# A change to a kernel

A Trainium2 kernel in raw Bass. Each change is traced through the code before it is run; then its result is given, and at the end why.

## The inputs

From the reference program:

~~~python
D_MODEL = 1024
BATCH = 1
SEQ = 256
DEPTH = 1
N_HEADS_ATTN = 8
HEAD_DIM = 64
ATTN_WIDTH = N_HEADS_ATTN * HEAD_DIM
IDX_HEADS = 8
IDX_DIM = 32
TOPK_MAX = 256
Q_BLOCK = 128
CONV_WIDTH = D_MODEL - ATTN_WIDTH
CONV_GROUPS = 8
CONV_K = 3
MIX_WIDTH = ATTN_WIDTH + CONV_WIDTH
ROPE_THETA = 500000.0
ROPE_DIM = HEAD_DIM // 4
D_FF = ((-(-8 * D_MODEL // 3)) + 255) // 256 * 256
DEEPNORM_ALPHA = (2.0 * DEPTH) ** 0.25
DEEPNORM_BETA = (8.0 * DEPTH) ** -0.25
EPS = 1e-5
NEG_INF = -1e30
IN_SPLITS = (ATTN_WIDTH, HEAD_DIM, HEAD_DIM, IDX_HEADS * IDX_DIM, IDX_DIM, IDX_HEADS,
             CONV_WIDTH, CONV_WIDTH, CONV_WIDTH)
IN_COLS = sum(IN_SPLITS)
DEPTH_2 = 2
N_MIXERS = 4
N_PER_MIXER = tuple((DEPTH_2 - m + N_MIXERS - 1) // N_MIXERS for m in range(N_MIXERS))
PLE_DIM = 256
ROPE_THETA_2 = 10000.0
EPS_2 = 1e-6
D_FF_2 = (-((-8 * D_MODEL) // 3) + 255) // 256 * 256
GLA_HEADS = 4
GLA_DK = D_MODEL // 2
GLA_DV = D_MODEL
GLA_HK = GLA_DK // GLA_HEADS
def setup_inputs(seed=0):
    out = dict(first_inputs(seed))
    for name, value in second_inputs(seed + 1).items():
        if name != "x":
            out[name + "_2"] = value
    return out
def setup_inputs(seed=0):
    import zlib
    import numpy as np
    out = dict(_drawn_inputs(seed))
    spreads = {}
    factors = {'ple_norm_2': 5.684,
     'gla_b_gate_f_2': 8.0,
     'gla_b_gate_b_2': 8.0,
     'diff_g_q_2': 3.644,
     'diff_g_k_2': 3.703,
     'diff_lam_q1_2': 2.864,
     'diff_lam_k1_2': 5.567,
     'diff_lam_k2_2': 6.176,
     'diff_g_sub_2': 2.796}
    for name, (base, spread) in spreads.items():
        noise = np.random.default_rng([zlib.crc32(name.encode()), seed]).standard_normal(out[name].shape)
        drawn = base * np.exp(spread * noise) if base else spread * noise
        out[name] = jnp.asarray(drawn.astype(out[name].dtype))
    for name, factor in factors.items():
        out[name] = (out[name] * factor).astype(out[name].dtype)
    return out
~~~

## The kernel

This version passes the check below. Parts that the changes do not touch are left out, as marked.

~~~python
from contextlib import ExitStack
import numpy as np
import concourse.bass as bass
from concourse import mybir
F32 = mybir.dt.float32
F32R = mybir.dt.float32r
ALU = mybir.AluOpType
ACT = mybir.ActivationFunctionType
AX = mybir.AxisListType.X
P = 128
T = 256
D = 1024
KT = D // P
# ... lines 14 to 16 left out
HD = 64
# ... lines 18 to 32 left out
ROWS_A = [("b_ada", 48), ("ln1_g", 8), ("ln1_b", 8), ("ln2_g", 8), ("ln2_b", 8),
          ("attn_norm_g", 4), ("conv_norm_g", 4), ("conv_w", 12)]
ROWS_B = [("norm_mix_2", 16), ("norm_ffn_2", 16), ("ple_norm_2", 16), ("gla_b_gate_f_2", 4),
# ... lines 36 to 38 left out
    at, n = {}, 0
    for name, k in rows:
        at[name] = n
        n += k
    return at, n
COL_A, NA = column_of(ROWS_A)
COL_B, NB = column_of(ROWS_B)
CONSTS = [("ident", P), ("blk", P), ("rot_q", P), ("rot_i", P), ("rot_d", P), ("cos_q", T), ("sin_q", T),
          ("cos_i", T), ("sin_i", T), ("cos_d", T), ("sin_d", T), ("causal", 3 * P), ("gla_mask", 2 * P)]
COL_C, NC = column_of(CONSTS)
def shape_constants():
# ... lines 50 to 104 left out
        ph.s0, ph.j0, ph.tile0, ph.used0 = len(slabs), used["split"] // 4, tile, used[ph.by]
        if ph.slot is None:
            ph.slot = 1 - slot
        ph.landed, ph.free = [], []
# ... lines 109 to 119 left out
        ph.next = next((q for q in phases[n + 1:] if q.split), None) if ph.ahead else None
    return phases
PHASES = plan()
PH = {ph.name: ph for ph in PHASES}
# ... lines 124 to 149 left out
class Steps:
    def __init__(self, eng, own):
        self.eng, self.own, self.n = eng, own, {}
    def seen(self, sem, k=1):
        self.n[sem.name] = self.n.get(sem.name, 0) + k
    def next(self, sem, k=1):
        self.seen(sem, k)
        self.eng.wait_ge(sem, self.n[sem.name])
    def again(self, sem=None, less=0):
        sem = sem or self.own
        wait(self.eng, sem, self.n.get(sem.name, 0) - less)
    def did(self, ins, sem=None):
        sem = sem or self.own
        self.seen(sem)
        ins.then_inc(sem, 1)
    def link(self, ins, sem=None):
        self.did(ins, sem)
        self.again(sem)
class Banks:
# ... lines 169 to 173 left out
    def claim(self, b, sem):
        self.settle(b)
        self.n[sem.name] = self.n.get(sem.name, 0) + 1
        self.last[b.name] = (sem, self.n[sem.name])
        return self.n[sem.name]
# ... lines 179 to 181 left out
def build(nc, a, out, stop=None):
    ctx = ExitStack()
    with ctx:
# ... lines 185 to 199 left out
        const = sb("const", NC)
        ones = sb("ones", P)
        cols_a, cols_b = sb("cols_a", NA), sb("cols_b", NB)
        mod = sb("mod", 48)
        fold = sb("fold", 48)
        c_act = sb("c_act", 8)
# ... lines 206 to 215 left out
        res = sb("res", KT * T)
        om = sb("om", KT * T)
        ohi, olo = sb("ohi", KT * T, F32R), sb("olo", KT * T, F32R)
# ... lines 219 to 221 left out
        rstd = sb("rstd", T + 2)
        work = sb("work", 2048)
        acthi, actlo = sb("acthi", FT * T, F32R), sb("actlo", FT * T, F32R)
        U = place["acthi"]
        xin, pin = sb("xin", 2048, at=place["work"]), sb("pin", 1024, at=U)
        rows_a, rows_b, rows_c = (sb(f"rows_{n}", P, at=U + 1024 + P * i) for i, n in enumerate("abc"))
        early = [sb(f"early{i}", SLAB, at=U + 1408 + SLAB * i) for i in range(2)]
        sq, pp = sb("sq", 2048, at=U), sb("pp", 2048, at=U + 4096)
# ... lines 230 to 253 left out
        O = place["om"]
# ... lines 255 to 262 left out
        d_t1, d_t2 = sb("d_t1", 512, at=U + 10240), sb("d_t2", 512, at=U + 10752)
        d_nsq = sb("d_nsq", 2048, at=U)
        o_tok = sb("o_tok", 2048, at=O)
        G = [ctx.enter_context(nc.psum_tensor(f"gemm{i}", [P, 512], F32)) for i in range(4)]
        X = [ctx.enter_context(nc.psum_tensor(f"aux{i}", [P, 512], F32)) for i in range(4)]
        def sem(name):
# ... lines 269 to 274 stand in the diff
        hi_ready, lo_ready = sem("hi_ready"), sem("lo_ready")
        scaled_by_c, pool_summed, dve_summed = sem("scaled_by_c"), sem("pool_summed"), sem("dve_summed")
        z_done = sem("z_done")
        tile_done = sem("tile_done")
        dve_read = sem("dve_read")
        act_step, dve_step, pool_step = sem("act_step"), sem("dve_step"), sem("pool_step")
        setup_t, c_ready_t, c_ready, p_in = sem("setup_t"), sem("c_ready_t"), sem("c_ready"), sem("p_in")
        lam_sum, lam_exp = sem("lam_sum"), sem("lam_exp")
        om_ready, ohi_ready, olo_ready = sem("om_ready"), sem("ohi_ready"), sem("olo_ready")
        sq_ready, stat_done, sd_ready = sem("sq_ready"), sem("stat_done"), sem("sd_ready")
        squares_summed = sem("squares_summed")
        mean_done, mean_ready, centered, normed, res_ready = (
            sem("mean_done"), sem("mean_ready"), sem("centered"), sem("normed"), sem("res_ready"))
# ... lines 288 to 313 left out
        def C(name, n=P):
            return const[:, COL_C[name]:COL_C[name] + n]
        def A(name, t=0, n=1):
            return cols_a[:, COL_A[name] + t:COL_A[name] + t + n]
        def B(name, t=0, n=1):
            return cols_b[:, COL_B[name] + t:COL_B[name] + t + n]
        def tl(buf, t, n=1, w=T):
            if isinstance(t, int):
                return buf[:, t * w:(t + n) * w]
            return buf[:, bass.ds(t * w, n * w)]
        def bc(ap, n):
            w = ap.shape[1]
            return ap.rearrange("p (r n) -> p r n", r=1).to_broadcast([P, n, w])
        def v3(ap, n):
            return ap.rearrange("p (r n) -> p r n", r=n)
# ... lines 329 to 366 left out
        sources = {
# ... lines 368 to 371 left out
            "gate_up0": gate_up(a["w_gate"][0], 0, a["w_up"][0], 0), "down0": down(a["w_down"][0]),
            "gla_z": z_slab,
            "gla_q": columns(gla_in, 0), "gla_k": columns(gla_in, 512), "gla_v": columns(gla_in, 1024),
# ... lines 375 to 384 left out
        def on(name):
            return stop is None or PH[name].s0 < PH[stop].s0
# ... lines 387 to 401 left out
        def _(sp):
            sp.dma_start(rows_c[0:KT, :], a["c"][0].rearrange("(r n) -> r n", n=P)).then_inc(c_in, 16)
            sp.dma_start(ident, a["shape_constants"][:, 0:P]).then_inc(c_in, 16)
            for ph in PHASES:
# ... lines 406 to 409 left out
                if not ph.ring:
                    i = int(ph.name[3:]) - 2
                    for dst, src in sources[ph.name](0, early[i]):
                        sp.dma_start(dst, src).then_inc(early_in[i], 16)
                    continue
                def load(at, ph=ph):
                    slot = (ph.slot + at.parity) % 2
                    if ph.free[0 if at.it is not None else at.i] is not None:
                        by = {f[0] for f in (ph.free[1:] if at.it is not None else [ph.free[at.i]])}
                        assert len(by) == 1
                        done = reader_done[by.pop()]
                        sp.wait_ge(done, at.of([f[1] if f else 0 for f in ph.free]))
                    for dst, src in sources[ph.name](at.i, slot):
# ... lines 423 to 428 stand in the diff
                    sp.wait_ge(out_read, 2 * (tt + 1))
                    sp.dma_start(out[0, tt * P:(tt + 1) * P, :], tl(o_tok, tt, w=D)).then_inc(stored, 16)
                sp.wait_ge(stored, 16 * TT)
        @block.gpsimd
        def _(pool):
# ... lines 434 to 437 left out
            def rope_cosines(r):
                src, tiles, cos = ((2, (0, 1), "cos_q"), (4, (2, 3), "cos_q"), (8, (4, 7), None), (8, (5, 6), "cos_i"))[r]
                pool.wait_ge(rope_src, src)
                if r == 0:
                    pool.wait_ge(const_in, 16)
                if cos:
                    me.did(pool.tensor_tensor(v3(tl(rope_out, tiles[0], 2), 2), v3(tl(rope_in, tiles[0], 2), 2),
                                              bc(C(cos, T), 2), ALU.mult), rope_cos)
# ... lines 446 to 451 stand in the diff
            POOL_ROPES = {4: (2, 3)}
            def sum_slab(i):
                ph = PH[f"ada{i}"]
                w = raw[ph.slot]
                me.next(scaled_by_c)
                me.link(pool.tensor_tensor(w[:, 0:2048], w[:, 0:2048], w[:, 2048:4096], ALU.add))
                me.link(pool.tensor_tensor(w[:, 0:1024], w[:, 0:1024], w[:, 1024:2048], ALU.add))
                wait(pool, mod_done, half_free(i))
                pool.wait_ge(olo_ready, KT)
                me.did(pool.tensor_tensor(tl(macc, mod_half(i), w=512), w[:, 0:512], w[:, 512:1024], ALU.add), pool_summed)
            for i in POOL_SLABS:
                ph = PH[f"ada{i}"]
                if on(ph.name):
                    by, count = ph.free[0]
# ... lines 466 to 472 left out
            def ffn(k):
                ph = PH[f"gate_up{k}"]
                n0 = FT * k
                def body(at):
                    for j in range(2):
# ... lines 478 to 483 left out
                        if not (isinstance(t, int) and t == 0):
                            wait(pool, acthi_ready, n)
                            pool.tensor_tensor(tl(actlo, t - 1), tl(prod, 1 - j), tl(acthi, t - 1).bitcast(F32),
                                               ALU.subtract).then_inc(actlo_ready, 1)
                rounds(pool, ph, body)
                wait(pool, acthi_ready, n0 + FT)
                pool.tensor_tensor(tl(actlo, FT - 1), tl(prod, 1), tl(acthi, FT - 1).bitcast(F32),
                                   ALU.subtract).then_inc(actlo_ready, 1)
            SQ_BEFORE = {"gla_z": 4 + 4 + 4, "gate_up1": GH, "gate_up2": 4}
            def skip_squares(name):
                me.seen(sq_ready, SQ_BEFORE[name])
            def sum_squares():
                me.next(sq_ready, 2)
                me.did(pool.tensor_tensor(sq_sum[:, :], tl(sq, 0), tl(sq, 1), ALU.add))
                for t in range(2, KT):
                    me.next(sq_ready)
                    me.again()
                    ins = pool.tensor_tensor(sq_sum[:, :], sq_sum[:, :], tl(sq, t), ALU.add)
                    me.did(ins) if t < KT - 1 else me.did(ins, squares_summed)
            def ple(k):
                for t in range(KT):
                    me.next(ple_sig)
                    if t == 0:
                        me.next(pp_ready, KT)
# ... lines 508 to 516 stand in the diff
                for d in range(2):
                    me.link(pool.memset(seg[d][:, :], 1.0))
                    edge = 0 if d == 0 else CH - 1
                    me.did(pool.memset(v3(seg[d][:, :], 16)[:, :, edge:edge + 1], 0.0), seg_ready)
            if on("gla_r"):
                for d in range(2):
# ... lines 523 to 538 left out
            if on("diff_v"):
                for r in range(8):
# ... lines 541 to 544 left out
                    me.did(pool.tensor_tensor(v3(d_t1[:, :], 2), v3(tl(buf, t, 2), 2), bc(C("cos_d", T), 2),
                                              ALU.mult), qk_cos)
            if on("gate_up2"):
                skip_squares("gate_up2")
                sum_squares()
                ffn(2)
            if on("ple_proj2"):
                sum_squares()
                ple(2)
# ... lines 554 to 564 stand in the diff
                    ap = a[name]
                    flat_ap = ap.rearrange(" ".join("abc"[:len(ap.shape)]) + " -> (" + " ".join("abc"[:len(ap.shape)]) + ")")
                    act.dma_start(rows[n:n + k, :], flat_ap.rearrange("(r n) -> r n", n=P)).then_inc(params_in, 16)
                    n += k
            for n, name in enumerate(("diff_lam_q1_2", "diff_lam_k1_2", "diff_lam_q2_2", "diff_lam_k2_2")):
# ... lines 570 to 575 stand in the diff
                if q == 0:
                    act.wait_ge(landed[slot], at.of(ph.landed))
                act.activation(whi[hslot][:, q * w:(q + 1) * w], raw[slot][:, q * w:(q + 1) * w],
                               ACT.Copy).then_inc(hi_ready, 1)
            def ahead(ph, at, q):
                nxt = follow(ph, at)
                if nxt is None or not on(nxt[0].name):
                    return
                if q == 0:
                    wait(act, tile_done, at.lin(ph.tile0, ph.tiles))
                split(*nxt, q)
            def prep(order=range(KT), free=None, squares=False, then=None):
                if free:
                    wait(act, tile_done, free)
                for t in order:
                    me.next(om_ready)
                    me.did(act.activation(tl(ohi, t), tl(om, t), ACT.Copy), ohi_ready)
                    if then:
                        then(t)
                    if squares:
                        me.did(act.activation(tl(sq, t), tl(res, t), ACT.Square), sq_ready)
            def root(bank, n, scale, e, dst, done=stat_done, ready=sd_ready):
                me.next(done)
                me.link(act.activation(dst, bank[:, 0:n], ACT.Ln, bias=eps[:, e:e + 1], scale=scale))
                me.did(act.activation(dst, dst, ACT.Exp, scale=-0.5), ready)
            def roots(pairs, scale, e, done=stat_done, ready=sd_ready):
                for bank, dst in pairs:
                    me.next(done)
                    me.did(act.activation(dst, bank[:, :], ACT.Ln, bias=eps[:, e:e + 1], scale=scale))
                me.again()
                for bank, dst in pairs:
                    me.did(act.activation(dst, dst, ACT.Exp, scale=-0.5), ready)
            def group_root(groups, src, buf, scale, e, banks, then=None):
                for n, g in enumerate(groups):
                    me.next(mixed_ready, 2)
                    me.did(act.activation(tl(buf, 2 * g, 2), tl(src, 2 * g, 2), ACT.Square), sq_ready)
                if then:
                    then()
                roots([(banks[n], tl(buf, 2 * g, 2)) for n, g in enumerate(groups)], scale, e)
            act.wait_ge(set_zero, 3)
# ... lines 616 to 622 stand in the diff
                def one(ph, at, t):
                    wait(act, tile_done, at.lin(ph.tile0 + t + 1, ph.tiles))
                    bank, n = bank_of(ph, at, t)
                    kw = {"scale": scale_of(t)} if scale_of else {}
                    me.did(act.activation(dst_of(at, t), bank[:, 0:n], ACT.Copy, **kw), sem_)
                return one
            def gemm(name, one=None, after=None):
                if not on(name):
                    return
                ph = PH[name]
                def body(at):
                    for t in range(ph.tiles):
                        for q in quarters(ph, t):
                            ahead(ph, at, q)
                        if one:
                            one(ph, at, t)
                        if after:
                            after(at, t)
                rounds(act, ph, body)
            def scale_by_c(i):
                ph = PH[f"ada{i}"]
                act.wait_ge(side_in, 16 * (POOL_SLABS.index(i) + 1))
                for k in range(KT):
                    w = raw[ph.slot][:, 512 * k:512 * (k + 1)]
                    ins = act.activation(w, w, ACT.Copy, scale=c_act[:, k:k + 1])
                me.did(ins, scaled_by_c)
            gemm("in_q", evac(lambda at, t: tl(rope_in, t), rope_src))
# ... lines 650 to 666 left out
            if on("ada11"):
                group_root((2, 3), mixed, mix_sq, 1.0 / HD, 0, X[0:2])
                prep(order=(4, 5, 6, 7), free=PH["in_gb"].tile0 + 4)
                scale_by_c(7)
                for i in range(NH + 1):
                    if i < NH:
                        me.next(max_ready)
                        for qt, (c0, n) in enumerate(((0, P), (P, 2 * P))):
                            ap = logit[:, 384 * (i % 2) + c0:384 * (i % 2) + c0 + n]
                            ins = act.activation(ap, ap, ACT.Exp, bias=neg_max[:, 2 * (i % 2) + qt:2 * (i % 2) + qt + 1],
                                                 accum_out=sums[:, 2 * (i % 2) + qt:2 * (i % 2) + qt + 1])
                        me.did(ins, exp_done)
                    if i >= 1:
# ... lines 680 to 682 left out
                        me.did(act.activation(tl(prob_t, (i - 1) % 2, w=384), G[2 + (i - 1) % 2][:, 0:384],
                                              ACT.Copy), pt_ready)
            if on("out0"):
                group_root((0, 1), mixed, mix_sq, 1.0 / HD, 0, X[0:2],
                           lambda: [split(PH["out0"], At(0), q) for q in range(4)])
                prep(order=(0, 1, 2, 3))
            gemm("out0")
            def layer_norm(n, squares):
                for t in range(0, KT, 2):
                    me.next(centered)
# ... lines 693 to 702 stand in the diff
                n0 = FT * k
                def high(n, t, j):
                    wait(act, prod_done, n + 1)
                    act.activation(tl(acthi, t), tl(prod, j), ACT.Copy).then_inc(acthi_ready, 1)
                def after(at, t):
                    if t % 2 == 0:
# ... lines 709 to 713 left out
                    act.activation(tl(sg, j), tl(gt, j), ACT.Silu).then_inc(silu_done, 1)
                    if not (isinstance(m, int) and m == 0):
                        high(n - 1, m - 1, 1 - j)
                gemm(f"gate_up{k}", after=after)
# ... lines 718 to 722 left out
            if on("gla_z"):
                layer_norm(1, True)
                root(X[0], T + 2, 1.0 / D, 1, rstd[:, :])
            gemm("gla_q")
            gemm("gla_k")
            if on("gla_v"):
                for d in range(2):
                    act.wait_ge(la_read, 2 * d + 2)
                    me.link(act.activation(g_b[d][:, :], g_la[d][:, :], ACT.Abs))
                    me.link(act.activation(g_b[d][:, :], g_b[d][:, :], ACT.Exp, scale=-1.0))
                    me.did(act.activation(g_b[d][:, :], g_b[d][:, :], ACT.Ln, bias=ones[:, 0:1]), lg_ready)
            def v_dst(buf):
                return lambda at, t: buf[:, t * D + at.i * 512:t * D + at.i * 512 + 512]
            v_scale = lambda t: rstd[:, T + t:T + t + 1]
            if on("gla_v"):
                act.wait_ge(z_ready, 1)
            ph = PH["gla_v"]
            v_evac = evac(v_dst(g_v), v_ready, v_scale)
            def gla_after(at, t):
                if at.i == 1 and t == 0:
                    for d in range(2):
                        me.next(b_ready)
                        me.did(act.activation(g_la[d][:, :], g_b[d][:, :], ACT.Exp, scale=1.0 / TAU), grow_ready)
                        me.did(act.activation(g_ke[d][:, :], g_b[d][:, :], ACT.Exp, scale=-1.0 / TAU), grow_ready)
                if at.i == 1 and t == 1:
                    for d in range(2):
                        me.next(dist_ready)
                        me.did(act.activation(g_b[d][:, :], g_b[d][:, :], ACT.Exp, scale=1.0 / TAU), fall_ready)
# ... lines 751 to 768 left out
            def ple(k):
# ... lines 770 to 774 left out
                def after(at, t):
# ... lines 776 to 786 left out
            for base, name in ((0, "diff_q"), (4, "diff_k")):
                def after(at, t, base=base):
# ... lines 789 to 802 left out
            if on("out2"):
                for i in range(NH + 1):
                    if i < NH:
                        me.next(max_ready)
                        for c in range(2):
                            for qt in range(2):
# ... lines 809 to 811 left out
                                ins = act.activation(tl(d_p, 4 * (i % 2) + 2 * c + qt),
                                                     G[2 * (i % 2) + c][:, qt * T:(qt + 1) * T], ACT.Exp,
                                                     bias=neg_max[:, n:n + 1], scale=HD ** -0.5,
# ... lines 815 to 829 left out
        def _(dve):
            me = Steps(dve, dve_step)
            def low(ph, at, q):
# ... lines 833 to 835 left out
                dve.tensor_tensor(wlo[hslot][:, q * w:(q + 1) * w], raw[slot][:, q * w:(q + 1) * w],
                                  whi[hslot][:, q * w:(q + 1) * w].bitcast(F32), ALU.subtract).then_inc(lo_ready, 1)
            def gemm(name, one=None, after=None):
                if not on(name):
                    return
                ph = PH[name]
                def body(at):
                    for t in range(ph.tiles):
                        nxt = follow(ph, at)
                        if nxt is not None and on(nxt[0].name):
                            for q in quarters(ph, t):
                                low(*nxt, q)
                        if one:
                            wait(dve, tile_done, at.lin(ph.tile0 + t + 1, ph.tiles))
                            one(at, t, bank_of(ph, at, t)[0])
                        if after:
                            after(at, t)
                rounds(dve, ph, body)
            def prep(make, order=range(KT), free=None):
                if free:
                    wait(dve, tile_done, free)
                def rest(t):
                    me.next(ohi_ready)
                    me.did(dve.tensor_tensor(tl(olo, t), tl(om, t), tl(ohi, t).bitcast(F32), ALU.subtract), olo_ready)
                last = None
                for t in order:
                    me.did(make(t), om_ready)
                    if last is not None:
                        rest(last)
                    last = t
                rest(last)
            def modulate(i):
                ph = PH[f"ada{i}"]
                if ph.ring:
                    src, came = raw[ph.slot], (landed[ph.slot], ph.landed[0])
                else:
                    src, came = early[i - 2], (early_in[i - 2], 16)
# ... lines 873 to 875 left out
                me.link(dve.tensor_scalar(acc, src[:, 0:512], c_act[:, 0:1], None, ALU.mult))
                for k in range(1, KT - 1):
                    me.link(dve.scalar_tensor_tensor(acc, src[:, 512 * k:512 * (k + 1)], c_act[:, k:k + 1], acc,
                                                     ALU.mult, ALU.add))
                k = KT - 1
                me.did(dve.scalar_tensor_tensor(acc, src[:, 512 * k:512 * (k + 1)], c_act[:, k:k + 1], acc,
                                                ALU.mult, ALU.add), dve_summed)
            dve.wait_ge(set_zero, 3)
# ... lines 884 to 906 stand in the diff
                bank = G[2 + layer]
                me.link(dve.tensor_copy(tl(p_hi, layer, w=512), bank[:, :]))
                me.did(dve.tensor_tensor(tl(p_lo, layer, w=512), bank[:, :], tl(p_hi, layer, w=512).bitcast(F32),
                                         ALU.subtract), dve_read)
            me.did(dve.memset(v3(upad[:, :], 4)[:, :, 0:2], 0.0))
            lam4 = lam_in[:, :].rearrange("p (e s n) -> p e s n", e=2, s=2)
            me.link(dve.tensor_tensor(lam4[:, :, 0, :], lam4[:, :, 0, :], lam4[:, :, 1, :], ALU.mult))
            me.did(dve.tensor_reduce(lam[:, 0:2], lam4[:, :, 0, :], AX, ALU.add), lam_sum)
            me.next(lam_exp)
            me.link(dve.tensor_tensor(lam[:, 4:5], lam[:, 3:4], lam[:, 2:3], ALU.subtract))
            me.link(dve.tensor_scalar(lam[:, 4:5], lam[:, 4:5], -LAMBDA_INIT, None, ALU.add))
            me.did(dve.tensor_scalar(lam[:, 5:6], B("diff_g_sub_2"), 1.0 - LAMBDA_INIT, None, ALU.mult))
            def rope(r):
# ... lines 920 to 925 left out
                else:
                    t = (0, 2, None, 5)[r]
                    me.did(dve.tensor_tensor(v3(tl(mixed, t, 2), 2), v3(bank[:, :], 2),
                                             bc(C("sin_i" if r == 3 else "sin_q", T), 2), ALU.mult), rot_read)
                    pairs = ((t, 2),)
                me.next(rope_cos)
                me.again(rot_read)
                for t, n in pairs:
                    ins = dve.tensor_tensor(tl(rope_out, t, n), tl(rope_out, t, n), tl(mixed, t, n), ALU.add)
                me.did(ins, roped)
            gemm("in_q")
# ... lines 937 to 941 left out
            if on("in_gc"):
# ... lines 943 to 945 left out
                me.link(dve.tensor_scalar(v3(vtok[:, :], 2)[:, :, 64:72], v3(vtok[:, :], 2)[:, :, 64:72],
# ... lines 947 to 986 left out
            def group_make(src, buf, gain):
                def make(t):
                    if t % 2 == 0:
                        me.next(sd_ready)
                    return dve.scalar_tensor_tensor(tl(om, t), tl(src, t), gain(t), tl(buf, t), ALU.mult, ALU.mult)
                return make
            if on("ada11"):
# ... lines 994 to 997 left out
                for i in range(NH + 2):
# ... lines 999 to 1011 left out
                    if 1 <= i <= NH:
                        me.next(exp_done)
                        s = (i - 1) % 2
                        me.link(dve.reciprocal(rsum[:, 2 * s:2 * s + 2], sums[:, 2 * s:2 * s + 2]))
# ... lines 1016 to 1023 left out
                me.link(dve.tensor_tensor(mod[:, 16:48], X[3][:, 16:48], A("b_ada", 16, 32), ALU.add), mod_read)
                me.link(dve.tensor_scalar(mod[:, 32:40], mod[:, 32:40], 1.0, None, ALU.add))
                me.did(dve.tensor_tensor(fold[:, 0:8], A("ln1_g", 0, 8), mod[:, 32:40], ALU.mult))
                me.link(dve.tensor_tensor(fold[:, 8:16], A("ln1_b", 0, 8), mod[:, 32:40], ALU.mult))
                me.did(dve.tensor_tensor(fold[:, 8:16], fold[:, 8:16], mod[:, 24:32], ALU.add))
# ... lines 1029 to 1031 left out
                me.link(dve.tensor_tensor(fold[:, 40:48], A("ln2_b", 0, 8), B("norm_mix_2", 0, 8), ALU.mult))
            if on("out0"):
                for q in range(4):
                    low(PH["out0"], At(0), q)
                me.again(mixed_ready)
                prep(mix_make, order=(0, 1, 2, 3))
            def residual(gate=None):
                def one(at, t, bank):
                    m = at.lin(t, PH_tiles[0])
                    if gate is None:
                        ins = dve.tensor_tensor(tl(res, m), bank[:, 0:T], tl(res, m), ALU.add)
                    else:
                        g = mod[:, gate + m:gate + m + 1] if isinstance(m, int) else mod[:, bass.ds(m + gate, 1)]
                        ins = dve.scalar_tensor_tensor(tl(res, m), bank[:, 0:T], g, tl(res, m), ALU.mult, ALU.add)
                    ins.then_inc(dve_read, 1)
                return one
            PH_tiles = [4]
            def add_to_residual(name, gate=None):
                PH_tiles[0] = PH[name].tiles
                gemm(name, residual(gate))
                if on(name):
                    me.seen(dve_read, PH[name].tiles * PH[name].n)
            add_to_residual("out0", 16)
            def layer_norm(n):
                me.again(dve_read)
                me.next(mean_done)
                me.link(dve.tensor_scalar(mean[:, :], X[0][:, 0:T], 1.0 / D, None, ALU.mult), mean_ready)
                for t in range(0, KT, 2):
                    me.did(dve.tensor_tensor(v3(tl(res, t, 2), 2), v3(tl(res, t, 2), 2), bc(mean[:, :], 2),
# ... lines 1061 to 1073 stand in the diff
                me.again(dve_read)
                me.again(ple_added)
                prep(lambda t: dve.tensor_scalar(tl(om, t), tl(res, t), gain(t), None, ALU.mult), free=free)
            def ffn(k):
                if not on(f"gate_up{k}"):
                    return
                n0 = FT * k
                def one(at, t, bank):
# ... lines 1082 to 1087 left out
                    else:
                        ins = dve.tensor_tensor(dst, bank[:, 0:T], rstd[:, 0:T], ALU.mult)
                    ins.then_inc(gate_in if t % 2 == 0 else up_in, 1)
                gemm(f"gate_up{k}", one)
                if k == 0:
                    dve.wait_ge(res_ready, KT)
                add_to_residual(f"down{k}", 40 if k == 0 else None)
            def ple(k):
                if not on(f"ple_proj{k}"):
                    return
                rms(lambda t: B("ple_norm_2", KT * (k - 1) + t), PH[f"gate_up{k}"].tile0 + 4 * PH[f"gate_up{k}"].n)
                gemm(f"ple_proj{k}")
                root()
                def add(t):
                    me.next(ple_prod)
                    me.did(dve.tensor_tensor(tl(res, t), tl(res, t), tl(prod, t % 2), ALU.add), ple_added)
                def one(at, t, bank):
                    m = 4 * at.i + t
                    wait(dve, ple_sig, KT * (k - 1) + m - 1)
                    me.did(dve.tensor_tensor(tl(gt, t % 2), bank[:, 0:T], rstd[:, 0:T], ALU.mult), ple_in)
                    if m:
                        add(m - 1)
                gemm(f"ple_gate{k}", one)
                add(KT - 1)
# ... lines 1112 to 1114 left out
            if on("gla_z"):
# ... lines 1116 to 1118 left out
                for o in (0, 32):
                    ins = dve.tensor_tensor(g_z[o:o + RANK, :], X[1][o:o + RANK, 0:T], rstd[o:o + RANK, 0:T], ALU.mult)
# ... lines 1121 to 1168 left out
            if on("out1"):
# ... lines 1170 to 1195 left out
                def make(t):
                    if t % 4 == 0:
                        me.next(sd_ready)
                    if t % 2 == 0:
                        me.next(gated)
                    return dve.scalar_tensor_tensor(tl(om, t), tl(g_r, t), B("gla_g_out_2", t % 2), tl(g_rs, t // 2),
                                                    ALU.mult, ALU.mult)
                prep(make, free=PH["gla_r"].tile0 + 8)
            if on("out1"):
                dve.wait_ge(res_ready, 2 * KT)
# ... lines 1206 to 1229 left out
            for base, name in ((0, "diff_q"), (4, "diff_k")):
                def after(at, t, base=base):
# ... lines 1232 to 1282 left out
        def _(pe):
# ... lines 1284 to 1294 left out
            def gemm(name, freed, shape="plain", olo_from=None, order=range(KT), after=None, before=None):
# ... lines 1296 to 1299 left out
                def body(at):
# ... lines 1301 to 1306 left out
                    for t in range(ph.tiles):
# ... lines 1308 to 1331 left out
                        for n_, k in enumerate(ks):
                            if first and t == 0 and olo_from is not None:
                                pe.wait_ge(olo_ready, olo_from + n_ + 1)
# ... lines 1335 to 1339 left out
                            else:
                                src = {"down": (acthi, actlo), "ple": (p_hi, p_lo)}.get(shape, (ohi, olo))
# ... lines 1342 to 1344 left out
                        if after:
                            after(at, t)
# ... lines 1347 to 1363 left out
            def stats(tok=False):
                banks.claim(X[0], sd_ready)
                me.next(squares_summed)
                me.seen(sq_ready, KT)
                ins = pe.matmul(X[0][:, 0:T], ones[:, :], sq_sum[:, :], start=True, stop=True)
                for tt in range(TT if tok else 0):
                    ins = pe.matmul(X[0][:, T + tt:T + tt + 1], sq_sum[:, tt * P:(tt + 1) * P], ones[:, 0:1],
                                    start=True, stop=True, skip_group_check=True)
                ins.then_inc(stat_done, 1)
            def group_stats(groups, mat, buf, ready_banks):
                for n, g in enumerate(groups):
                    bank = ready_banks[n % len(ready_banks)]
                    banks.claim(bank, sd_ready)
                    me.next(sq_ready)
                    pe.matmul(bank[:, :], mat, tl(buf, 2 * g, 2), start=True, stop=True).then_inc(stat_done, 1)
            def modulation(i):
                ph = PH[f"ada{i}"]
                pe.wait_ge(pool_summed if i in POOL_SLABS else dve_summed, ph.used0 + 1)
                for m in range(4):
                    o = 512 * mod_half(i) + P * m
                    ins = pe.matmul(X[3][:, 4 * i + m:4 * i + m + 1], macc[:, o:o + P], ones[:, 0:1],
                                    start=True, stop=True, skip_group_check=True)
                ins.then_inc(mod_done, 1)
            pe.wait_ge(c_in, 32)
            banks.claim(X[3], c_ready)
# ... lines 1389 to 1395 stand in the diff
                                           tl(xin, tt, w=D)[:, (2 * n + k) * P:(2 * n + k + 1) * P], ident)
# ... lines 1397 to 1409 stand in the diff
            for layer in range(2):
                bank = G[2 + layer]
                banks.claim(bank, dve_read)
                for k in range(2):
                    for tt in range(TT):
                        o = layer * 512 + tt * 256 + k * P
                        ins = pe.transpose(bank[:, k * T + tt * P:k * T + (tt + 1) * P], pin[:, o:o + P], ident)
                ins.then_inc(setup_t, 1)
            banks.claim(X[3], mod_read)
            gemm("in_q", rope_src, olo_from=0)
            gemm("in_idx", rope_src)
            def rotate(r):
                bank = X[(0, 1, 2, 0)[r]]
                banks.claim(bank, rot_read)
# ... lines 1424 to 1439 left out
            if on("ada5"):
                modulation(4)
            if on("in_hc"):
                pe.wait_ge(roped, 4)
                for h in range(IH):
                    banks.claim(G[h % 4], relu_done)
# ... lines 1446 to 1450 left out
            gemm("in_hc", dve_read)
            if on("ada6"):
                modulation(5)
            gemm("in_gb", mixed_ready)
            if on("ada11"):
                group_stats((2, 3), C("blk"), mix_sq, X[0:2])
                def scores(i):
                    banks.claim(G[i % 2], score_read)
# ... lines 1459 to 1490 left out
            def mean_sums(tiles):
                for t in tiles:
                    if t == 0:
                        banks.claim(X[0], mean_ready)
                    pe.wait_ge(dve_read, STREAM[0] + t + 1)
                    ins = pe.matmul(X[0][:, 0:T], ones[:, :], tl(res, t), start=(t == 0), stop=(t == KT - 1))
                    if t == KT - 1:
                        ins.then_inc(mean_done, 1)
            def layer_norm():
                mean_sums(range(KT - 1, KT))
                banks.claim(X[1], sd_ready)
                for t in range(KT):
                    if t % 2 == 0:
                        me.next(sq_ready)
                    ins = pe.matmul(X[1][:, 0:T], ones[:, :], tl(sq, t), start=(t == 0), stop=(t == KT - 1))
                ins.then_inc(stat_done, 1)
            if on("out0"):
                group_stats((0, 1), C("blk"), mix_sq, X[0:2])
            OPERANDS = [8]
            STREAM = [banks.n[dve_read.name]]
            gemm("out0", dve_read, olo_from=8, order=(4, 5, 6, 7, 0, 1, 2, 3),
                 after=lambda at, t: mean_sums([4 * at.i + t - 1]) if 4 * at.i + t else None)
            def ffn(k, stat):
                if not on(f"gate_up{k}"):
                    return
                def after(at, t):
                    if stat and t == 0 and at.it is None and at.i == 0:
                        stats()
                gemm(f"gate_up{k}", gate_in, shape="gate_up", olo_from=next_operand(), after=after)
                STREAM[0] = banks.n[dve_read.name]
# ... lines 1521 to 1523 left out
                gemm(f"down{k}", dve_read, shape="down", before=before,
                     after=lambda at, t: mean_sums([KT - 2]) if k == 0 and at.it is None and at.i == KT - 1 else None)
            def ple(k):
# ... lines 1527 to 1530 left out
                stats()
                gemm(f"ple_gate{k}", ple_in, olo_from=start)
            if on("gate_up0"):
                layer_norm()
            ffn(0, False)
# ... lines 1536 to 1542 stand in the diff
                banks.claim(X[1], z_ready)
                for k in range(KT):
                    pe.wait_ge(olo_ready, start + k + 1)
# ... lines 1546 to 1552 stand in the diff
                for b in range(4):
                    banks.claim(X[b], la_read)
                    for half in range(2):
                        t = 2 * (b % 2) + half
                        ins = pe.matmul(X[b][:, half * T:(half + 1) * T],
                                        wgate[32 * (b // 2):32 * (b // 2) + RANK, P * t:P * (t + 1)],
                                        g_z[32 * (b // 2):32 * (b // 2) + RANK, :], start=True, stop=True)
                    ins.then_inc(la_done, 1)
            gemm("gla_k", dve_read)
            gemm("gla_v", v_ready, shape="token")
            gemm("gla_r", r_ready)
            if on("out1"):
# ... lines 1565 to 1567 left out
                def outputs(h):
                    bank = X[2 + h % 2]
                    banks.claim(bank, go_read)
# ... lines 1571 to 1589 left out
                for h in range(GH + 1):
                    if h < GH:
                        banks.claim(G[0], gs_read)
# ... lines 1593 to 1598 left out
                        banks.claim(G[1], kt_ready)
# ... lines 1600 to 1641 left out
            for base, name in ((0, "diff_q"), (4, "diff_k")):
                def after(at, t, base=base):
# ... lines 1644 to 1719 left out
~~~

## The check

Each version is built for the chip and then run in the instruction-level simulator with its race detector on. The run must end, and the outputs must be finite and agree with the reference within bounds. A version can fail by a data race, a semaphore race, a deadlock, NaN or inf, wrong values, a read of memory that it has not written, or a refusal by the build. The simulator fills memory that was never written with NaN and refuses most reads of bytes that still belong to an earlier tile.

## Change 1, to the kernel above

~~~diff
--- before.py
+++ after.py
@@ -269,6 +269,8 @@
             return ctx.enter_context(nc.semaphore(name))
         landed = [sem("landed0"), sem("landed1")]
         side_in = sem("side_in")
+        late_scaled = sem("late_scaled")
+        res_in, mod_set = sem("res_in"), sem("mod_set")
         c_in, early_in = sem("c_in"), [sem("early_in0"), sem("early_in1")]
         params_in, gates_in, const_in, x_in = sem("params_in"), sem("gates_in"), sem("const_in"), sem("x_in")
         set_zero = sem("set_zero")
@@ -423,6 +425,7 @@
                         sp.dma_start(dst, src).then_inc(landed[slot], 16)
                 rounds(sp, ph, load)
                 if ph.name == "ada1":
+                    sp.wait_ge(params_in, 16 * (len(ROWS_A) + len(ROWS_B) + 4))
                     sp.dma_start(v3(xin[:, :], 2), a["x"][0].rearrange("(t p) n -> p t n", p=P)).then_inc(x_in, 16)
             if stop is None:
                 for tt in range(TT):
@@ -446,6 +449,12 @@
                 else:
                     pool.tensor_tensor(tl(rope_out, 4), tl(rope_in, 4), C("cos_q", T), ALU.mult)
                     me.did(pool.tensor_tensor(tl(rope_out, 7), tl(rope_in, 7), C("cos_i", T), ALU.mult), rope_cos)
+            if on("in_q"):
+                pool.wait_ge(res_in, 4)
+                pool.wait_ge(mod_set, 1)
+                for t in range(KT):
+                    me.did(pool.tensor_scalar(tl(om, t), tl(res, t), mod[:, 8 + t:9 + t], mod[:, t:t + 1],
+                                              ALU.mult, ALU.add), om_ready)
             if on("in_v"):
                 rope_cosines(0)
                 rope_cosines(1)
@@ -508,9 +517,16 @@
                     if t >= 2:
                         pool.wait_ge(ple_added, KT * (k - 1) + t - 1)
                     me.did(pool.tensor_tensor(tl(prod, t % 2), tl(sg, t % 2), tl(pp, t), ALU.mult), ple_prod)
+            def late_tiles(n):
+                pool.wait_ge(sd_ready, (5, 6)[n])
+                for t in (4, 6):
+                    me.did(pool.tensor_tensor(v3(tl(res, t, 2), 2), v3(tl(res, t, 2), 2), bc(rstd[:, 0:T], 2),
+                                              ALU.mult), late_scaled)
             if on("gate_up0"):
+                late_tiles(0)
                 ffn(0)
             if on("gla_z"):
+                late_tiles(1)
                 skip_squares("gla_z")
                 sum_squares()
                 pool.wait_ge(z_ready, 1)
@@ -554,11 +570,6 @@
         @block.scalar
         def _(act):
             me = Steps(act, act_step)
-            act.wait_ge(c_ready_t, 1)
-            me.did(act.activation(c_act[:, :], X[3][:, 48:56], ACT.Silu), c_ready)
-            act.dma_start(const[:, P:NC], a["shape_constants"][:, P:NC]).then_inc(const_in, 16)
-            act.dma_start(pin[:, :].rearrange("p (l t n) -> p l t n", l=2, t=2),
-                          a["p_2"].rearrange("l b (t p) n -> p l (b t) n", p=P)).then_inc(p_in, 16)
             for rows, spec in ((rows_a, ROWS_A), (rows_b, ROWS_B)):
                 n = 0
                 for name, k in spec:
@@ -570,6 +581,16 @@
                 act.dma_start(lam_in[:, n * HD:(n + 1) * HD], a[name].to_broadcast([P, HD])).then_inc(params_in, 16)
             act.dma_start(wgate[0:RANK, :], a["gla_w_gate_f_2"][0]).then_inc(gates_in, 16)
             act.dma_start(wgate[32:32 + RANK, :], a["gla_w_gate_b_2"][0]).then_inc(gates_in, 16)
+            act.wait_ge(c_ready_t, 1)
+            me.did(act.activation(c_act[:, :], X[3][:, 48:56], ACT.Silu), c_ready)
+            act.wait_ge(params_in, 16 * (len(ROWS_A) + len(ROWS_B) + 4))
+            for n, bank in enumerate((X[0], X[1], X[2], G[1])):
+                me.next(setup_t)
+                me.did(act.activation(tl(res, n, w=512), bank[:, :], ACT.Copy), res_in)
+            act.wait_ge(early_in[1], 16)
+            act.dma_start(const[:, P:NC], a["shape_constants"][:, P:NC]).then_inc(const_in, 16)
+            act.dma_start(pin[:, :].rearrange("p (l t n) -> p l t n", l=2, t=2),
+                          a["p_2"].rearrange("l b (t p) n -> p l (b t) n", p=P)).then_inc(p_in, 16)
             def split(ph, at, q):
                 slot, w = (ph.slot + at.parity) % 2, ph.cols // 4
                 hslot = (ph.j0 + at.parity) % 2
@@ -616,7 +637,11 @@
             if on("in_q"):
                 for q in range(4):
                     split(PH["in_q"], At(0), q)
-                prep()
+                act.wait_ge(mod_set, 1)
+                for t in range(KT):
+                    me.did(act.activation(tl(ohi, t), tl(res, t), ACT.Identity, bias=mod[:, t:t + 1],
+                                          scale=mod[:, 8 + t:9 + t]), ohi_ready)
+                    me.seen(om_ready)
             act.wait_ge(lam_sum, 1)
             me.did(act.activation(lam[:, 2:4], lam[:, 0:2], ACT.Exp), lam_exp)
             def evac(dst_of, sem_, scale_of=None):
@@ -693,10 +718,14 @@
                     me.did(act.activation(tl(sq, t, 2), tl(res, t, 2), ACT.Square), sq_ready)
                 root(X[1], T, 1.0 / D, 0, rstd[:, 0:T])
                 g, b = (fold[:, 16:24], fold[:, 24:32]) if n == 0 else (A("ln2_g", 0, 8), A("ln2_b", 0, 8))
-                def then(t):
-                    me.link(act.activation(tl(res, t), tl(res, t), ACT.Identity, bias=b[:, t:t + 1],
-                                           scale=g[:, t:t + 1]), res_ready)
-                prep(free=PH["out0" if n == 0 else "down0"].tile0 + 8, squares=squares, then=then)
+                prep(free=PH["out0" if n == 0 else "down0"].tile0 + 8)
+                for t in range(KT + 1):
+                    if t < KT:
+                        me.did(act.activation(tl(res, t), tl(res, t), ACT.Identity, bias=b[:, t:t + 1],
+                                              scale=g[:, t:t + 1]), res_ready)
+                    if squares and t:
+                        me.again(res_ready, less=int(t < KT))
+                        me.did(act.activation(tl(sq, t - 1), tl(res, t - 1), ACT.Square), sq_ready)
             def ffn(k):
                 if not on(f"gate_up{k}"):
                     return
@@ -884,23 +913,24 @@
             dve.wait_ge(c_ready, 1)
             modulate(0)
             modulate(1)
-            for n, bank in enumerate((X[0], X[1], X[2], G[1])):
-                me.next(setup_t)
-                me.did(dve.tensor_copy(tl(res, n, w=512), bank[:, :]), dve_read)
+            dve.wait_ge(setup_t, 5)
+            me.seen(setup_t, 5)
+            me.did(dve.tensor_copy(cols_b[:, :], G[0][:, P:P + NB]))
+            me.did(dve.tensor_copy(cols_a[:, :], G[0][:, 0:NA]), dve_read)
             modulate(2)
             modulate(3)
-            me.next(setup_t)
-            me.did(dve.tensor_copy(cols_b[:, :], G[0][:, P:P + NB]))
-            me.did(dve.tensor_copy(cols_a[:, :], G[0][:, 0:NA]), dve_read)
             dve.wait_ge(mod_done, 4)
             me.again(dve_read)
             me.link(dve.tensor_tensor(mod[:, 0:16], X[3][:, 0:16], A("b_ada", 0, 16), ALU.add), mod_read)
-            me.link(dve.tensor_scalar(mod[:, 8:16], mod[:, 8:16], 1.0, None, ALU.add))
+            me.did(dve.tensor_scalar(mod[:, 8:16], mod[:, 8:16], 1.0, None, ALU.add), mod_set)
             if on("in_q"):
-                prep(lambda t: dve.tensor_scalar(tl(om, t), tl(res, t), mod[:, 8 + t:9 + t], mod[:, t:t + 1],
-                                                 ALU.mult, ALU.add))
                 for q in range(4):
                     low(PH["in_q"], At(0), q)
+                for t in range(KT):
+                    dve.wait_ge(om_ready, t + 1)
+                    me.seen(om_ready)
+                    me.next(ohi_ready)
+                    me.did(dve.tensor_tensor(tl(olo, t), tl(om, t), tl(ohi, t).bitcast(F32), ALU.subtract), olo_ready)
             me.did(dve.tensor_scalar(res[:, :], res[:, :], ALPHA, None, ALU.mult))
             for layer in range(2):
                 me.next(setup_t)
@@ -1061,13 +1091,17 @@
                                              ALU.subtract), centered)
                 me.next(sd_ready)
                 me.again(centered)
-                for t in range(0, KT, 2):
-                    me.did(dve.tensor_tensor(v3(tl(res, t, 2), 2), v3(tl(res, t, 2), 2), bc(rstd[:, 0:T], 2),
-                                             ALU.mult))
-                me.again()
+                def scaled_tiles(t):
+                    if t in (0, 2):
+                        me.link(dve.tensor_tensor(v3(tl(res, t, 2), 2), v3(tl(res, t, 2), 2), bc(rstd[:, 0:T], 2),
+                                                  ALU.mult))
+                    elif t in (4, 6):
+                        me.next(late_scaled)
                 g, b = (fold[:, 0:8], fold[:, 8:16]) if n == 0 else (fold[:, 32:40], fold[:, 40:48])
-                prep(lambda t: dve.tensor_scalar(tl(om, t), tl(res, t), g[:, t:t + 1], b[:, t:t + 1], ALU.mult, ALU.add),
-                     free=PH["out0" if n == 0 else "down0"].tile0 + 8)
+                def make(t):
+                    scaled_tiles(t)
+                    return dve.tensor_scalar(tl(om, t), tl(res, t), g[:, t:t + 1], b[:, t:t + 1], ALU.mult, ALU.add)
+                prep(make, free=PH["out0" if n == 0 else "down0"].tile0 + 8)
             def root():
                 me.next(sd_ready)
             def rms(gain, free):
@@ -1389,7 +1423,7 @@
             pe.transpose(X[3][:, 48:56], rows_c[0:KT, :], ident[0:KT, 0:KT]).then_inc(c_ready_t, 1)
             pe.wait_ge(x_in, 16)
             for n, bank in enumerate((X[0], X[1], X[2], G[1])):
-                banks.claim(bank, dve_read)
+                banks.claim(bank, res_in)
                 for k in range(2):
                     for tt in range(TT):
                         ins = pe.transpose(bank[:, k * T + tt * P:k * T + (tt + 1) * P],
@@ -1397,13 +1431,11 @@
                 ins.then_inc(setup_t, 1)
             pe.wait_ge(set_zero, 3)
             banks.claim(X[3], mod_read)
-            for i in range(2):
-                modulation(i)
             pe.wait_ge(params_in, 16 * (len(ROWS_A) + len(ROWS_B) + 4))
             banks.claim(G[0], dve_read)
             pe.transpose(G[0][:, 0:NA], rows_a[0:NA, :], ident[0:NA, 0:NA])
             pe.transpose(G[0][:, P:P + NB], rows_b[0:NB, :], ident[0:NB, 0:NB]).then_inc(setup_t, 1)
-            for i in range(2, 4):
+            for i in range(4):
                 modulation(i)
             pe.wait_ge(const_in, 16)
             pe.wait_ge(p_in, 16)
@@ -1536,7 +1568,6 @@
             if on("gla_z"):
                 layer_norm()
                 start = next_operand()
-                stats(tok=True)
                 ph = PH["gla_z"]
                 slot = ph.slot
                 pe.wait_ge(landed[slot], ph.landed[0])
@@ -1546,7 +1577,7 @@
                     ins = pe.matmul(X[1][0:48, 0:T], raw[slot][:, 48 * k:48 * (k + 1)], tl(om, k),
                                     start=(k == 0), stop=(k == KT - 1))
                 ins.then_inc(z_done, 1)
-            gemm("gla_q", dve_read)
+            gemm("gla_q", dve_read, after=lambda at, t: stats(tok=True) if t == 0 else None)
             if on("gla_k"):
                 pe.wait_ge(z_ready, 1)
                 pe.wait_ge(gates_in, 32)
~~~

### Trace

1. Hunks in order.
- New semaphores `late_scaled`, `res_in`, `mod_set`.
- SP waits for all `params_in` before the x load.
- Pool makes the in_q operand `om` from `res` and `mod`, then increments `om_ready`.
- Pool gains `late_tiles`: `res` tiles 4..7 times `rstd`, counted on `late_scaled`.
- ACT issues the parameter DMAs first. It then makes `c_act`, copies X[0..2] and G[1] into `res` (`res_in`), waits for `early_in[1]`, and issues the const and pin DMAs.
- ACT computes `ohi` straight from `res` and `mod`.
- ACT `layer_norm` splits the `res` update from `prep` and delays the squares by one tile.
- DVE drops the `res` copies, copies the columns earlier, increments `mod_set`, and only forms `olo` for in_q.
- DVE `layer_norm` scales tiles 0..3 and takes 4..7 from Pool.
- PE claims four banks with `res_in`, orders all modulations after the row transposes, and moves `stats(tok=True)` into gla_q.

2. SP and startup: does the `params_in` wait close a cycle? ACT now issues those DMAs before any of its waits. SP has already issued rows_c, ident, ada0 and ada1. Then x lands, PE transposes it, and `setup_t` reaches 4. PE next needs `set_zero` and `params_in` for the G[0] transposes, which bring `setup_t` to 5. None of this depends on a later ACT or DVE step, apart from `c_ready`, which comes from the c transpose. No cycle appears.

3. `setup_t` counts. ACT takes values 1, 2, 3 and 4. DVE waits for 5, records 5, then uses 6 and 7 for the two p layers. Only PE increments it. `dve_read` now gets 1 from the columns; PE claims G[0] with `dve_read` as number 1, and G[2], G[3] as 2 and 3. The counts agree, and `STREAM` is read from `banks.n`, so it follows. The four `res_in` claims settle at 1..4.

4. Column copies: `cols_b` increments `dve_step` and `cols_a` increments `dve_read`. `me.again(dve_read)` covers the read of `A("b_ada")`. The G[0] transposes follow `params_in`. X[3] columns 0:16 are written after the X[3] claim, and DVE waits for `mod_done` 4. The `link` on `mod[:,0:16]` precedes the in-place add on columns 8:16, which increments `mod_set`.

5. Pool operand: `pool.wait_ge(res_in, 4)` covers all 2048 columns of `res`, and `mod_set` 1 covers both scalar columns. The operands are SBUF fp32, so GpSimd touches no PSUM. Trips t=0, 3 and 7 write `om` tiles and bring `om_ready` to 1, 4 and 8. DVE waits for `om_ready` t+1 and for `ohi_ready` t+1 before `olo`. The later ALPHA scale of `res` comes after both counts reach 8, so the Pool and ACT reads are finished. The DVE and ACT tallies of `om_ready` both reach 8 through `seen`.

6. ACT high part: who orders the read of `res` here?
The writes are `me.did(act.activation(tl(res, n, w=512), bank[:, :], ACT.Copy), res_in)`. `did` attaches an increment but does not wait. The read is `act.activation(tl(ohi, t), tl(res, t), ACT.Identity, ...)`. Between them ACT waits for `early_in[1]`, `set_zero` 3, the landed slab inside `split`, and `mod_set` 1. There is no `me.again(res_in)` and no wait on `om_ready`, only `me.seen(om_ready)`.

7. Could one of those waits imply `res_in` transitively?
- `early_in[1]` comes from an SP load with no wait on ACT's `res` copies shown.
- The in_q slab's landing depends on the freed ring slot, read by DVE in `modulate`, whose order rests on `c_ready` and slab loads. `c_ready` is incremented before the `res` copies.
- `mod_set` comes from DVE, which waited on `setup_t` 5, `mod_done` 4 and its own sums.
- `setup_t` is raised by the PE transposes, not by ACT's evacuation.
- `mod_done` follows `dve_summed`, `set_zero`, `params_in` and the settle of X[3]. The `res_in` claims settle only when X[0..2] or G[1] is claimed again, after the modulations.

So `res_in` is in nobody's history when ACT reaches the read. Pool does wait for it, but its `om_ready` is not waited on by ACT.

8. Does being on one engine excuse it? The Trainium skill, in its VectorE page, warns that a same-engine read after write is not made safe without a semaphore, with stale reads seen also for a ScalarE accumulator output used by the next op. It also says one intervening op removed that staleness on silicon, and four splits stand between here. A race detector ordering by semaphores would not credit that distance. The code's own ACT chains all carry waits: `link` in `root`, `me.again()` in `roots`, and the new `me.again(res_ready, less=...)` before squares. This one carries none, so tile 0 (written by copy n=0) through tile 7 (copy n=3) are read unordered.

9. `late_tiles`: `sd_ready` gets 2 + 2 from the group roots, then 5 and 6 from the two norms. Root follows the PE sums over `sq`, which follow ACT's squares, which follow `centered`, so Pool's in-place product is ordered after every earlier reader. DVE takes `late_scaled` at t=4 and t=6, one for two tiles each, before its `om` reads. ACT overwrites `res` only after `prep` has consumed eight `om_ready`. That closes.

10. ACT squares: at t=1, `res_ready` less 1 covers tile 0; at t=8, less 0 covers tile 7. The number of `sq_ready` increments stays 8.

11. Moved stats: gla_q tile 0 runs first. Its split weights were prepared ahead, and its bank was last read in down0. Then stats waits for `squares_summed`, fed by Pool after `late_tiles(1)`. ACT's root then writes `rstd` and DVE can finish z. PE's `z_ready` wait comes after gla_q. The remaining gla_q tiles use banks that DVE's reads already released, so no cycle is visible; the body of `gemm` is left out.

12. Weighing: the counts, startup order and the gla_z move hold. The ACT read of `res` after its own `res_in` copies has no ordering wait, direct or transitive, and is met early on every schedule. The values would probably be right, since the copies finish long before, so the expected failure is the detector reporting a data race on `res`. The doubt left is whether the detector credits same-engine distance. The forecast is a data race.

Verdict before the run: it fails with a data race (chance of passing: 17 in 100).

### Result

The version failed with a data race.

~~~text
RaceCondition: Single-core race (core 0)
READ(res_72) without proper synchronization with prior op WRITE(res_72) which is Activation instruction #25, but this READ is only synchronized with Activation instructions through #24.
Prior Instruction I-1194 : ACT Activation wait:S[setup_t]>=1 out=[dt.float32@res_72_set:[[2048, 128], [1, 512]]] in=[dt.float32@aux0_set:[[512, 128], [1, 512]], 0, 1, 0] func=ActivationFunctionType.Copy  update:S[res_in]++1
Current Instruction I-1211 : ACT Activation wait:S[mod_set]>=1 out=[dt.float32r@ohi_74_set:[[2048, 128], [1, 256]]] in=[dt.float32@res_72_set:[[2048, 128], [1, 256]], dt.float32@mod_59_set:[[48, 128], [1, 1]], dt.float32@mod_59_set+8:[[48, 128], [1, 1]], 0] func=ActivationFunctionType.Identity  update:S[ohi_ready]++1
~~~

## Trying a fix

Steps 6 and 7 found this: I-1194 is ACT's copy of aux0 into res_72 columns 0:512, and I-1211 reads columns 0:256 for `ohi` after only `mod_set`. History reaches #24, not copy #25. ACT must wait for its four `res_in` increments before the loop.

~~~diff
--- before.py
+++ after.py
@@ -638,4 +638,5 @@
                 for q in range(4):
                     split(PH["in_q"], At(0), q)
+                me.again(res_in)
                 act.wait_ge(mod_set, 1)
                 for t in range(KT):
~~~

ACT's own tally of `res_in` is 4, so `again` waits for every copy before any `ohi` read. Those copies need only PE transposes issued earlier, so no cycle arises and no count moves. The later `res` updates already wait through `om_ready` and `late_scaled`. The remaining risk is a second fault hidden behind this one, most likely in the moved gla_z statistics or in left-out lines that fix `dve_read` counts. Chance of passing: 82 in 100.

The patched version passed the check.

The pass confirms that ACT's wait for all four copies closes the race; the patched version was not run on a chip. It cures the fault and takes back no part of the change. The forecast's "need only PE transposes issued earlier" leaves out ACT's full `params_in` wait; the DMAs that meet it are issued before it, so it adds no cycle. Its risk about `dve_read` counts was a guess at left-out lines. No other printed place needs mending.

## Why change 1 failed

The rule comes from the message: a read after write on ACT needs the writer's completion in the reader's history. Before the change DVE copied the banks into `res` and made `om`, and ACT's `prep` read `om` after `me.next(om_ready)`, so ACT did not read `res` for this operand.

Harm on a chip is unclear. The Trainium skill's VectorE page says that program order does not protect a same-engine read after write and reports stale ScalarE accumulator reads, but it also says that one intervening DVE op removed the staleness. Here four split activations and a wait on a later DVE result stand between, and no chip run is shown.

The trace in hindsight. The forecast of a data race was right, and steps 6 and 7 decided it. One sentence of step 7 is too wide: `res_in` is not "in nobody's history", since Pool waits for all four; it is in no history that reaches ACT before the read. Step 8 said that a detector ordering by semaphores would not credit distance on one engine, and step 12 kept this as its doubt; the result shows that the detector does not credit it, since the four splits between did not help. Recounting gives 4 for `res_in`, 5 for `setup_t` before the column copies, 5 and 6 for `sd_ready` in `late_tiles`, and 8 `sq_ready` from the rewritten squares loop of the norm called with `squares` true (the loop over `centered` adds 4 in each norm). The slab landing in step 7 and the bank release in step 11 rest partly on left-out lines. The patched version keeps the startup order, `late_tiles` and the moved stats, so the check accepts them together.

To carry over. When a producer moves onto the engine that later reads its result, check that the reader's waits cover the producer's completion. A wait on the producer's own semaphore does so directly; a wait on another engine does so only if that engine's history at its increment includes the producer's completion.
